# Vector engine scheduling: pipelined prompt top-k rounds, attention-head loop order, and the start of the output transposes

A Trainium2 kernel in raw Bass, reviewed for correctness before it was run.

## The reference

~~~python
import jax, jax.numpy as jnp
from jax import lax
import numpy as np
D_MODEL = 1024
BATCH = 1
SEQ = 512
DEPTH = 2
DEC_BATCH = 8
DEC_SEQ = 4
PAST_LEN = 2048
PAGE_SIZE = 128
N_HEADS = 8
N_KV_HEADS = 2
HEAD_DIM = D_MODEL // N_HEADS
KV_GROUP = N_HEADS // N_KV_HEADS
ROT_DIM = HEAD_DIM // 4
IDX_HEADS = 8
IDX_DIM = 64
IDX_ROT = IDX_DIM // 4
TOPK_MAX = 256
CONV_CH = D_MODEL
CONV_W = 3
D_FF = 4 * D_MODEL
N_META = 16
ROPE_THETA = 500000.0
QBLK = 128
LN_EPS = 1e-5
ALPHA = (2 * DEPTH) ** 0.25
BETA = (8 * DEPTH) ** -0.25
Q_W = N_HEADS * HEAD_DIM
KV_W = N_KV_HEADS * HEAD_DIM
IQ_W = IDX_HEADS * IDX_DIM
SPLITS = (Q_W, KV_W, KV_W, IQ_W, IDX_DIM, IDX_HEADS, CONV_CH, CONV_CH, CONV_CH, D_MODEL, D_MODEL)
P_TOTAL = Q_W + 2 * KV_W + IQ_W + IDX_DIM + IDX_HEADS + 3 * CONV_CH + 2 * D_MODEL
kernel_name = 'dsa_shortconv_gated_hybrid_step'
def _layernorm(x, g, b):
    xf = x.astype(jnp.float32)
    mu = jnp.mean(xf, axis=-1, keepdims=True)
    xc = xf - mu
    var = jnp.mean(jnp.square(xc), axis=-1, keepdims=True)
    y = xc * lax.rsqrt(var + LN_EPS) * g.astype(jnp.float32) + b.astype(jnp.float32)
    return y.astype(x.dtype)
def _rope(x, pos, rot):
    half = rot // 2
    inv = ROPE_THETA ** (-jnp.arange(half, dtype=jnp.float32) * 2.0 / rot)
    ang = pos.astype(jnp.float32)[:, None] * inv[None, :]
    ang = ang.reshape((1, pos.shape[0]) + (1,) * (x.ndim - 3) + (half,))
    cos = jnp.cos(ang).astype(x.dtype)
    sin = jnp.sin(ang).astype(x.dtype)
    x1 = x[..., :half]
    x2 = x[..., half:rot]
    return jnp.concatenate([x1 * cos - x2 * sin, x1 * sin + x2 * cos, x[..., rot:]], axis=-1)
def _project(x, w_in, pos):
    B, T = x.shape[0], x.shape[1]
    z = x @ w_in
    offs = []
    acc = 0
    for w in SPLITS[:-1]:
        acc += w
        offs.append(acc)
    q, k, v, qi, ki, wi, h, bg, cg, ga, gb = jnp.split(z, offs, axis=-1)
    q = _rope(q.reshape(B, T, N_HEADS, HEAD_DIM), pos, ROT_DIM)
    k = _rope(k.reshape(B, T, N_KV_HEADS, HEAD_DIM), pos, ROT_DIM)
    v = v.reshape(B, T, N_KV_HEADS, HEAD_DIM)
    qi = _rope(qi.reshape(B, T, IDX_HEADS, IDX_DIM), pos, IDX_ROT)
    ki = _rope(ki, pos, IDX_ROT)
    wi = wi * (IDX_HEADS ** -0.5)
    u = cg * h
    return q, k, v, qi, ki, wi, u, bg, ga, gb
def _index_scores(qi, ki, wi):
    s = jnp.einsum('bqhd,bld->bqhl', qi, ki).astype(jnp.float32) * (IDX_DIM ** -0.5)
    return jnp.einsum('bqhl,bqh->bql', jax.nn.relu(s), wi.astype(jnp.float32))
def _select(scores, qpos, topk):
    keypos = jnp.arange(scores.shape[-1])
    allowed = keypos[None, :] <= qpos[:, None]
    scores = jnp.where(allowed[None], scores, -jnp.inf)
    _, sel = lax.top_k(scores, topk)
    valid = sel <= qpos[None, :, None]
    return sel, valid
def _gathered_attention(q, kg, vg, valid):
    B, Q = q.shape[0], q.shape[1]
    qg = q.reshape(B, Q, N_KV_HEADS, KV_GROUP, HEAD_DIM)
    logits = jnp.einsum('bqngd,bqjnd->bqngj', qg, kg).astype(jnp.float32) * (HEAD_DIM ** -0.5)
    logits = jnp.where(valid[:, :, None, None, :], logits, -jnp.inf)
    p = jax.nn.softmax(logits, axis=-1).astype(vg.dtype)
    o = jnp.einsum('bqngj,bqjnd->bqngd', p, vg)
    return o.reshape(B, Q, N_HEADS * HEAD_DIM)
def _take_rows(rows, idx):
    return jax.vmap(lambda r, i: r[i])(rows, idx)
def _prompt_attention(q, k, v, qi, ki, wi, topk):
    B, T = q.shape[0], q.shape[1]
    nb = -(-T // QBLK)
    pad = nb * QBLK - T
    def blocks(a):
        a = jnp.pad(a, [(0, 0), (0, pad)] + [(0, 0)] * (a.ndim - 2))
        return a.reshape((B, nb, QBLK) + a.shape[2:]).swapaxes(0, 1)
    qpos = jnp.arange(nb * QBLK).reshape(nb, QBLK)
    def one(args):
        qb, qib, wib, pb = args
        sel, valid = _select(_index_scores(qib, ki, wib), pb, topk)
        return _gathered_attention(qb, _take_rows(k, sel), _take_rows(v, sel), valid)
    o = lax.map(one, (blocks(q), blocks(qi), blocks(wi), qpos))
    return o.swapaxes(0, 1).reshape(B, nb * QBLK, Q_W)[:, :T]
def _sample_attention(q, k_new, v_new, qi, ki_new, wi, pool_k, pool_v, pool_ki, page_table, topk):
    Bd, S = q.shape[0], q.shape[1]
    past = page_table.shape[1] * PAGE_SIZE
    ki_past = pool_ki[page_table].reshape(Bd, past, IDX_DIM)
    ki_all = jnp.concatenate([ki_past, ki_new], axis=1)
    qpos = past + jnp.arange(S)
    sel, valid = _select(_index_scores(qi, ki_all, wi), qpos, topk)
    is_past = (sel < past)[..., None, None]
    sp = jnp.minimum(sel, past - 1)
    phys = jnp.take_along_axis(page_table, (sp // PAGE_SIZE).reshape(Bd, -1), axis=1).reshape(sp.shape)
    off = sp % PAGE_SIZE
    sn = jnp.clip(sel - past, 0, S - 1)
    kg = jnp.where(is_past, pool_k[phys, off], _take_rows(k_new, sn))
    vg = jnp.where(is_past, pool_v[phys, off], _take_rows(v_new, sn))
    return _gathered_attention(q, kg, vg, valid)
def _short_conv(u, past, conv_w):
    T = u.shape[1]
    up = jnp.concatenate([past, u], axis=1)
    y = conv_w[0] * up[:, 0:T]
    for j in range(1, CONV_W):
        y = y + conv_w[j] * up[:, j:j + T]
    return y, up[:, -(CONV_W - 1):]
def _merge_and_ffn(x, attn, cy, bg, ga, gb, w_oa, w_ob, w_o, ln1_g, ln1_b, w_up, w_down, ln2_g, ln2_b):
    branch_a = attn @ w_oa
    branch_b = (bg * cy) @ w_ob
    mix = (jax.nn.sigmoid(ga) * branch_a + jax.nn.sigmoid(gb) * branch_b) @ w_o
    x = _layernorm(ALPHA * x + mix, ln1_g, ln1_b)
    hdn = jnp.square(jax.nn.relu(x @ w_up))
    return _layernorm(ALPHA * x + hdn @ w_down, ln2_g, ln2_b)
def setup_inputs(seed: int = 0) -> dict:
    key = jax.random.key(seed)
    ks = jax.random.split(key, 24)
    n_pages = PAST_LEN // PAGE_SIZE
    n_pool = (DEC_BATCH * n_pages * 5) // 4
    f32 = jnp.float32
    nrm = lambda k, s: jax.random.normal(k, s, f32)
    perm = jax.random.permutation(ks[0], n_pool)[:DEC_BATCH * n_pages]
    return {
        'x_prompt': nrm(ks[1], (BATCH, SEQ, D_MODEL)),
        'x_sample': nrm(ks[2], (DEC_BATCH, DEC_SEQ, D_MODEL)),
        'cache_k': nrm(ks[3], (DEPTH, n_pool, PAGE_SIZE, N_KV_HEADS, HEAD_DIM)),
        'cache_v': nrm(ks[4], (DEPTH, n_pool, PAGE_SIZE, N_KV_HEADS, HEAD_DIM)),
        'cache_idx_k': nrm(ks[5], (DEPTH, n_pool, PAGE_SIZE, IDX_DIM)),
        'state_conv': nrm(ks[6], (DEPTH, DEC_BATCH, CONV_W - 1, CONV_CH)),
        'page_table': perm.reshape(DEC_BATCH, n_pages).astype(jnp.int32),
        'meta_tokens': nrm(ks[7], (N_META, D_MODEL)),
        'w_in': nrm(ks[8], (DEPTH, D_MODEL, P_TOTAL)) * D_MODEL ** -0.5,
        'conv_w': nrm(ks[9], (DEPTH, CONV_W, CONV_CH)) * CONV_W ** -0.5,
        'w_attn_out': nrm(ks[10], (DEPTH, Q_W, D_MODEL)) * Q_W ** -0.5,
        'w_conv_out': nrm(ks[11], (DEPTH, CONV_CH, D_MODEL)) * CONV_CH ** -0.5,
        'w_o': nrm(ks[12], (DEPTH, D_MODEL, D_MODEL)) * (D_MODEL ** -0.5 * BETA),
        'ln1_g': 1.0 + 0.02 * nrm(ks[13], (DEPTH, D_MODEL)),
        'ln1_b': 0.02 * nrm(ks[14], (DEPTH, D_MODEL)),
        'w_up': nrm(ks[15], (DEPTH, D_MODEL, D_FF)) * D_MODEL ** -0.5,
        'w_down': nrm(ks[16], (DEPTH, D_FF, D_MODEL)) * (D_FF ** -0.5 * BETA),
        'ln2_g': 1.0 + 0.02 * nrm(ks[17], (DEPTH, D_MODEL)),
        'ln2_b': 0.02 * nrm(ks[18], (DEPTH, D_MODEL)),
    }
def reference(x_prompt, x_sample, cache_k, cache_v, cache_idx_k, state_conv, page_table, meta_tokens,
              w_in, conv_w, w_attn_out, w_conv_out, w_o, ln1_g, ln1_b, w_up, w_down, ln2_g, ln2_b):
    B = x_prompt.shape[0]
    S = x_sample.shape[1]
    past = page_table.shape[1] * PAGE_SIZE
    meta = jnp.broadcast_to(meta_tokens.astype(x_prompt.dtype)[None], (B, N_META, D_MODEL))
    xp = jnp.concatenate([meta, x_prompt], axis=1)
    xs = x_sample
    pos_p = jnp.arange(xp.shape[1])
    pos_s = past + jnp.arange(S)
    topk_p = min(TOPK_MAX, x_prompt.shape[1] // 4)
    topk_s = min(TOPK_MAX, (past + S) // 4)
    zero_past = jnp.zeros((B, CONV_W - 1, CONV_CH), xp.dtype)
    kp, vp, kip, cp, ksl, vsl, kisl, csl = [], [], [], [], [], [], [], []
    for l in range(DEPTH):
        lw = (w_attn_out[l], w_conv_out[l], w_o[l], ln1_g[l], ln1_b[l], w_up[l], w_down[l], ln2_g[l], ln2_b[l])
        q, k, v, qi, ki, wi, u, bg, ga, gb = _project(xp, w_in[l], pos_p)
        attn = _prompt_attention(q, k, v, qi, ki, wi, topk_p)
        cy, cstate = _short_conv(u, zero_past, conv_w[l])
        xp = _merge_and_ffn(xp, attn, cy, bg, ga, gb, *lw)
        kp.append(k)
        vp.append(v)
        kip.append(ki)
        cp.append(cstate)
        q, k, v, qi, ki, wi, u, bg, ga, gb = _project(xs, w_in[l], pos_s)
        attn = _sample_attention(q, k, v, qi, ki, wi, cache_k[l], cache_v[l], cache_idx_k[l], page_table, topk_s)
        cy, cstate = _short_conv(u, state_conv[l].astype(u.dtype), conv_w[l])
        xs = _merge_and_ffn(xs, attn, cy, bg, ga, gb, *lw)
        ksl.append(k)
        vsl.append(v)
        kisl.append(ki)
        csl.append(cstate)
    y_prompt = xp[:, N_META:]
    return (y_prompt, xs, jnp.stack(kp), jnp.stack(vp), jnp.stack(kip), jnp.stack(cp),
            jnp.stack(ksl), jnp.stack(vsl), jnp.stack(kisl), jnp.stack(csl))
_drawn_inputs = setup_inputs
def setup_inputs(seed=0):
    import zlib
    import numpy as np
    out = dict(_drawn_inputs(seed))
    spreads = {}
    factors = {}
    for name, (base, spread) in spreads.items():
        noise = np.random.default_rng([zlib.crc32(name.encode()), seed]).standard_normal(out[name].shape)
        drawn = base * np.exp(spread * noise) if base else spread * noise
        out[name] = __import__('jax').numpy.asarray(drawn.astype(out[name].dtype))
    for name, factor in factors.items():
        out[name] = (out[name] * factor).astype(out[name].dtype)
    return out
~~~

## The kernel before

This version passed the check below.

Parts that the change does not touch are left out, as marked.

~~~python
from contextlib import ExitStack, contextmanager
import concourse.bass as bass
from concourse import mybir
F32 = mybir.dt.float32
F32R = mybir.dt.float32r
BF16 = mybir.dt.bfloat16
I32 = mybir.dt.int32
U32 = mybir.dt.uint32
ACT = mybir.ActivationFunctionType
ALU = mybir.AluOpType
AX_X = mybir.AxisListType.X
P = 128
DM = 1024
KC = DM // P
DEPTH = 2
SEQ, N_META = 512, 16
RP = SEQ + N_META
NB, NS = 8, 4
RS = NB * NS
R = RP + RS
RH = R // 2
HEADS, KVH, HD = 8, 2, 128
GRP = HEADS // KVH
IH, ID = 8, 64
ROT, IDX_ROT = HD // 4, ID // 4
LAYER_LINKS, HEAD_LINKS = 378, 18
KV_W = KVH * HD
PAST, PAGE = 2048, 128
NPG = PAST // PAGE
TPP = PAST // P
KEYS_S = PAST + RS
TOPK_P, TOPK_S = SEQ // 4, 256
CW = 3
DFF = 4096
NG = DFF // DM
P_TOTAL = 7240
COL_Q, COL_K, COL_V, COL_QI, COL_KI = 0, 1024, 1280, 1536, 2048
COL_H, COL_BG, COL_CG, COL_GA, COL_GB = 2120, 3144, 4168, 5192, 6216
UE_W = 2 + RP + NB * (2 + NS)
ALPHA = float((2 * DEPTH) ** 0.25)
EPS = 1e-5
SC_HD = float(HD) ** -0.5
SC_WI = float(IH) ** -0.5 * float(ID) ** -0.5
NEG_KEY = -3.0e38
NEG_TAKEN = -3.3e38
NEG_CUT = -3.2e38
NEG_MASK = -1.0e30
TILES = [(0, 128), (128, 128), (256, 128), (384, 128), (512, 16), (528, 32)]
PTILES = TILES[:5]
KW = [min(c + 128, RP) for c, _ in PTILES]
USES = (73, 72)
QH, GA, GATES, CONV, AO, WO, MLP = -1, 0, 1, 5, 6, 7, 8
ORDER = (4, 0, 1, 2, 3)
def phase_use(s, ph):
    return (9, 8)[s] + 4 * ph
def gate_use(k, c):
    return k % 2, c * 2 + (phase_use(k % 2, GATES) + k // 2)
def keys(r):
    return (KW[r] + P - 1) // P
def apart(eng, started):
    eng.sem_inc(started, 1)
class Chain:
    def __init__(self, eng, sem, started):
        self.eng, self.sem, self.started, self.base, self.k = eng, sem, started, 0, 0
    def link(self, ins, alone=False):
        ins.then_inc(self.sem, 1)
        self.k += 1
        self.eng.wait_ge(self.sem, self.base + self.k)
        if alone:
            apart(self.eng, self.started)
    @contextmanager
    def fori(self, n, per):
        apart(self.eng, self.started)
        with self.eng.Fori(0, n) as i:
            base, k = self.base, self.k
            self.base, self.k = base + k + i * per, 0
            yield i
            assert self.k == per, (self.k, per)
        self.base, self.k = base, k + n * per
def trunk_program(nc, a):
    with ExitStack() as ctx:
        def sb(name, shape, dt):
            return ctx.enter_context(nc.sbuf_tensor(name, shape, dt))
        def arena(name, nbytes):
            off = (nc.sbuf_base + 31) // 32 * 32
            sb(name, [P, nbytes // 4], F32)
            return off
        def at(name, shape, dt, off):
            return nc.alloc_sbuf_tensor_at(name, shape, dt, offset=off)
        BIG = KC * R * 4
        X = sb("X", [P, KC, R], F32)
        off_axh, off_axl, off_ahh, off_ahl = (arena(n, BIG) for n in ("r_axh", "r_axl", "r_ahh", "r_ahl"))
        AXh, AXl = at("AXh", [P, KC, R], F32R, off_axh), at("AXl", [P, KC, R], F32R, off_axl)
        AHh, AHl = at("AHh", [P, KC, R], F32R, off_ahh), at("AHl", [P, KC, R], F32R, off_ahl)
        KVB = [[at(f"KVB{h}{b4}", [P, TPP // 2, KV_W], F32, (off_axh, off_axl, off_ahh, off_ahl)[2 * h + b4 // 2]
                   + b4 % 2 * (TPP // 2 * KV_W * 4)) for b4 in range(4)] for h in range(2)]
        IKB = [at(f"IKB{g}", [P, 4, TPP, ID], F32, o) for g, o in enumerate((off_ahh, off_ahl))]
        RELU_S = [at(f"RELU_S{g}", [P, KEYS_S], F32, o) for g, o in enumerate((off_ahh, off_ahl))]
        off_q = arena("r_q", BIG)
        Q = at("Q", [P, KC, R], F32, off_q)
        SD = at("SD", [P, R], F32, off_q)
        RSTD = at("RSTD", [P, R], F32, off_q + 4 * R)
        XS, SS = at("XS", [P, R], F32, off_q + 8 * R), at("SS", [P, R], F32, off_q + 12 * R)
        off_sg = arena("r_sg", BIG)
        SG = at("SG", [P, KC, R], F32, off_sg)
        QI = at("QI", [P, 4, R], F32, off_sg)
        QIl = at("QIl", [P, 4, R], F32R, off_sg)
        KIT = [at(f"KIT{i}", [P, 512], F32, off_sg + 4 * 4 * R + i * 2048) for i in range(4)]
        SQ = at("SQ", [P, KC, R], F32, off_sg)
        off_bb = arena("r_bb", BIG)
        BB = at("BB", [P, KC, R], F32, off_bb)
        TK, o = [None], off_bb
        for r in range(1, 5):
            TK.append(at(f"TK{r}", [P, KW[r]], F32, o))
            o += 4 * KW[r]
        KNS = [at(f"KNS{i}", [P, KV_W], F32, o + 1024 * i) for i in range(2)]
        RELU_P = [at(f"RELU_P{i}", [P, RP], F32, o + 2048 + 2112 * i) for i in range(2)]
        ROPE = at("ROPE", [P, R], F32, o + 2048 + 4224)
        KDh = at("KDh", [P, RP], F32R, o + 2048 + 4224 + 4 * R)
        off_u = arena("r_u", 14528)
        UE = at("UE", [P, UE_W], F32, off_u)
        CY = at("CY", [P, R], F32, off_u + 2336)
        ICOS, ISIN = at("ICOS", [P, R], F32, off_u), at("ISIN", [P, R], F32, off_u + 2240)
        QCOS, QSIN = at("QCOS", [32, R], F32, off_u + 4480), at("QSIN", [32, R], F32, off_u + 6720)
        KI, KD = at("KI", [P, R], F32, off_u + 8960), at("KD", [P, R], F32, off_u + 11200)
        KDl = at("KDl", [P, R], F32R, off_u + 11200)
        QS = at("QS", [P, NB, IH, NS], F32, off_u + 13440)
        QST = at("QST", [P, RP], F32, off_u + 4576)
        PP = [at(f"PP{i}", [P, RP], F32, off_u + 6688 + 2112 * i) for i in range(2)]
        PPT = [at(f"PPT{i}", [P, w], F32, off_u + 10912 + 2048 * i) for i, w in enumerate((512, 384))]
        MS = at("MS", [RS, KEYS_S], BF16, off_u)
        QP = at("QP", [P, NB, KVH, HEADS, NS], F32, off_u + 4160)
        KTR = [at(f"KTR{i}", [P, 512], F32, off_u + 6208 + 2048 * i) for i in range(4)]
        MT = [at(f"MT{i}", [P, R], F32, off_u + 2240 * i) for i in range(4)]
        NAT = [at(f"NAT{i}", [P, DM], F32, off_u + 4096 * i) for i in range(2)]
        ST = [sb(f"ST{s}", [P, KC, P], F32) for s in range(2)]
        WH = [sb(f"WH{s}", [P, KC, P], F32R) for s in range(2)]
        WL = [sb(f"WL{s}", [P, KC, P], F32R) for s in range(2)]
        KT = sb("KT", [P, KVH, R], F32)
        VN = sb("VN", [P, 6, KV_W], F32)
# ... lines 141 to 145 left out
        TKS = at("TKS", [RS, KEYS_S], F32, o)
        PS_S = at("PS_S", [P, KEYS_S], F32, off_m)
        O_S = at("O_S", [P, KV_W], F32, off_m + 8320)
        VT = at("VT", [P, KVH, R], F32, off_m)
        PALL = at("PALL", [P, P], F32, off_m + 1024)
        SCN = at("SCN", [P, P], F32, off_m + 2 * 4 * R)
        QIh = [at(f"QIh{c}", [P, RP], F32R, off_m + (8 * R + 4 * P + 4 * RP * c if c < 3 else 0)) for c in range(4)]
        SELF = at("SELF", [RS, 2, P], F32, off_m)
        off_w = arena("r_w", 6 * (ID + IH) * 4)
        WKN = at("WKN", [P, 6, ID + IH], F32, off_w)
        CSN = at("CSN", [P, 2, P], F32, off_w)
# ... lines 157 to 165 left out
        PTT = sb("PTT", [P, 112], F32)
        PL = sb("PL", [P, 56], F32)
        SCT = sb("SCT", [P, P], F32)
        CSO = sb("CSO", [P, 18, KC], F32)
        WIB = sb("WIB", [P, 2, RS], F32)
        PTB = sb("PTB", [P, NB], I32)
        SEG = sb("SEG", [P, 1], F32)
        IDX = sb("IDX", [P, NB], U32)
        IDXH = sb("IDXH", [P, 2, NB], U32)
        top = sb("top", [P, 4, 8], F32)
        st = sb("st", [P, 16], F32)
        stp = sb("stp", [P, 2, 4], F32)
        eps = sb("eps", [P, 1], F32)
        PS = [ctx.enter_context(nc.psum_tensor(f"PS{s}", [P, 2, 512], F32)) for s in range(2)]
        PB = ctx.enter_context(nc.psum_tensor("PB", [P, 4, 512], F32))
        def sem(name):
            return ctx.enter_context(nc.semaphore(name))
# ... lines 183 to 187 left out
        started = sem("started")
        a_ready = sem("a_ready")
        dve_own = sem("dve_own")
        const_in, x_in = sem("const_in"), [sem(f"x_in{i}") for i in range(2)]
# ... lines 192 to 216 left out
        xs_ready, ln_red, ln_hi = sem("xs_ready"), sem("ln_red"), sem("ln_hi")
        ln_sum, ln_dev, ln_sq, ln_var, ln_sd, ln_norm, ln_aff = (sem("ln_sum"), sem("ln_dev"), sem("ln_sq"),
                                                                sem("ln_var"), sem("ln_sd"), sem("ln_norm"), sem("ln_aff"))
        y_t, y_e, out_y = sem("y_t"), sem("y_e"), [sem(f"out_y{i}") for i in range(2)]
        block = ctx.enter_context(nc.Block())
# ... lines 222 to 231 left out
        def _(sp):
# ... lines 233 to 235 left out
            def wcol(v, l, col):
                return v[bass.ds(l, 1), :, :, bass.ds(col, P)].rearrange("o p c n -> (o p) c n")
            with nc.allow_non_contiguous_dma(reason="page ids, one word each"):
                for j in range(NPG):
# ... lines 240 to 294 left out
            for s in range(2):
                sp.wait_ge(loaded[s], 16 * (DEPTH * USES[s] + 1))
        @block.gpsimd
        def _(pool):
# ... lines 299 to 306 left out
            with pool.Fori(0, DEPTH) as l:
                pool.wait_ge(a_ready, l * 72 + 8)
                apart(pool, started)
                for n, t in (("c_icos", ICOS), ("c_isin", ISIN), ("c_qcos", QCOS), ("c_qsin", QSIN)):
# ... lines 311 to 324 left out
                for s in range(2):
                    rest(s, l * USES[s] + phase_use(s, CONV))
                def gather(g, h, rows):
                    for b4 in range(4):
                        b = 4 * g + b4
# ... lines 330 to 364 left out
        def _(pe):
            for s in range(2):
                pe.sem_inc(mm_done[s], 1)
            def unit(s, n, hi, lo, ready=None, first=True, last=True):
                pe.wait_ge(lo_done[s], n + 2)
                pe.wait_ge(evac_done[s], n + 1)
                for k in range(KC):
                    if ready is not None:
                        pe.wait_ge(a_ready, ready + k)
                    for x, y in ((WH[s], hi), (WL[s], hi), (WH[s], lo)):
                        for h in range(2):
# ... lines 376 to 391 left out
            with pe.Fori(0, DEPTH) as l:
# ... lines 393 to 497 left out
                for n in range(KVH):
                    apart(pe, started)
                    with pe.Fori(0, GRP) as i:
                        c = i + GRP * n
                        H = l * HEADS + c
# ... lines 503 to 529 left out
                        def p_values(i):
                            r = ORDER[i]
                            m = PTILES[r][1]
                            pe.wait_ge(pp_e, H * 5 + i + 1)
                            pe.wait_ge(op_e, H * 5 + i + 2)
# ... lines 535 to 577 left out
                for g in range(2):
# ... lines 579 to 593 left out
                    for q in range(8):
# ... lines 595 to 604 left out
                        if n == KVH - 1:
# ... lines 606 to 608 left out
                            pe.matmul(PB[:, c, :], selb[:, g, :], MS[:, 512 * c:512 * c + 512], start=False,
                                      stop=True).then_inc(ls_mm, 1)
                        if q == 3:
                            if g == 1:
                                pe.wait_ge(ot_e, l * 2 + 1)
                                apart(pe, started)
                            for b4 in range(4):
                                for m in range(KVH):
                                    pe.matmul(new_l[32 * b4:32 * b4 + 32, :],
                                              QP[:, 4 * g + b4, m].rearrange("p h s -> p (h s)"),
                                              KT[:, m, RP:R], start=(m == 0), stop=False)
                            pe.matmul(new_l, selb[:, g, :], MS[:, PAST:KEYS_S], start=False, stop=True).then_inc(ls_mm, 1)
                    def pt_transposes(c):
                        w, kn = (4, P) if c < 4 else (1, RS)
# ... lines 623 to 658 left out
                def layer_norm(j):
# ... lines 660 to 662 left out
                    for h in range(2):
                        pe.matmul(PS[0][:, h, 0:RH], ones[:, :], XS[:, RH * h:RH * h + RH],
                                  start=True, stop=True).then_inc(ln_sum, 1)
                    for h in range(2):
                        pe.wait_ge(ln_red, l * 4 + 2 * j + h + 1)
                        pe.matmul(PS[1][:, h, 0:RH], ones[:, :], SS[:, RH * h:RH * h + RH],
                                  start=True, stop=True).then_inc(ln_var, 1)
                layer_norm(0)
                pe.wait_ge(ln_sd, l * 4 + 2)
                apart(pe, started)
                with pe.Fori(0, NG) as g:
                    apart(pe, started)
                    with pe.Fori(0, 4) as i:
                        for s in range(2):
                            unit(s, l * USES[s] + g * 8 + i + phase_use(s, MLP), AXh, AXl,
                                 ready=l * 72 + 33 if s == 0 else None)
                    apart(pe, started)
                    with pe.Fori(0, 4) as i:
                        for s in range(2):
                            unit(s, l * USES[s] + g * 8 + i + phase_use(s, MLP + 1), AHh, AHl,
                                 ready=l * 72 + g * 8 + 41 if s == 0 else None)
                layer_norm(1)
                pe.wait_ge(ln_sd, l * 4 + 4)
            pe.wait_ge(a_ready, DEPTH * 72 + 8)
            for t, (c0, n) in enumerate([(16 + P * j, P) for j in range(4)] + [(RP, RS)]):
                if t >= 2:
                    pe.wait_ge(y_e, t - 1)
                for c in range(KC):
                    tr = pe.transpose(PS[t % 2][0:n, c // 4, P * (c % 4):P * (c % 4) + P], X[:, c, c0:c0 + n], ident[:, :])
                tr.then_inc(y_t, 1)
        @block.scalar
        def _(act):
            def high(s, n):
                act.wait_ge(loaded[s], n * 16 + 16)
                act.wait_ge(mm_done[s], n + 1)
                act.copy(WH[s][:, :, :], ST[s][:, :, :]).then_inc(hi_done[s], 1)
            def halves(dst):
                return dst.rearrange("p (h r) -> p h r", h=2)
            def evac(s, n, fn):
                high(s, n + 1)
                act.wait_ge(mm_done[s], n + 2)
                apart(act, started)
                fn().then_inc(evac_done[s], 1)
            for s in range(2):
                high(s, 0)
# ... lines 708 to 710 left out
            act.copy(selb[:, :, :], SELF[:, :, :])
            for t, (c0, n) in enumerate([(0, 16)] + [(16 + P * j, P) for j in range(4)] + [(RP, RS)]):
                act.wait_ge(setup_t, t + 1)
                for hb in range(2):
# ... lines 715 to 718 left out
            with act.Fori(0, DEPTH) as l:
                def use(s, n):
                    return l * USES[s] + n
                act.wait_ge(a_ready, l * 72 + 8)
                for s, n, dst in ((0, 0, QI[:, 0, :]), (1, 0, QI[:, 1, :]), (0, 1, QI[:, 2, :]), (1, 1, QI[:, 3, :]),
                                  (0, 2, KI[:, :]), (0, 3, KT[:, 0, :]), (1, 2, KT[:, 1, :]),
# ... lines 725 to 727 left out
                with act.Fori(0, 4) as i:
                    for s in range(2):
                        evac(s, l * USES[s] + i + phase_use(s, QH),
                             lambda: act.copy(halves(Q[:, bass.ds(i * 2 + s, 1), :].rearrange("p o r -> p (o r)")),
                                              PS[s][:, :, 0:RH]))
                act.wait_ge(ki_t, l + 1)
# ... lines 734 to 736 left out
                act.wait_ge(ki_e, l + 1)
                act.dma_start(a["o_ik"][bass.ds(l, 1), 0, 0:512, :].rearrange("o (t p) d -> (o p) t d", p=P),
                              WKN[:, 0:4, 0:ID]).then_inc(out_small, 16)
                act.dma_start(a["o_ik"][bass.ds(l, 1), 0, 512:RP, :].rearrange("o p d -> (o p) d"),
                              WKN[0:16, 4, 0:ID]).then_inc(out_small, 16)
                act.dma_start(a["o_iks"][bass.ds(l, 1)].rearrange("o b s d -> (o b s) d"),
                              WKN[0:RS, 5, 0:ID]).then_inc(out_small, 16)
                for t, (c0, n) in enumerate(TILES):
                    act.wait_ge(kv_t, l * 6 + t + 1)
                    if t >= 2:
# ... lines 747 to 751 left out
                    if t < 5:
                        kd = a["o_k"][bass.ds(l, 1), 0, c0:c0 + n].rearrange("o r h d -> (o r) (h d)")
                        vd = a["o_v"][bass.ds(l, 1), 0, c0:c0 + n].rearrange("o r h d -> (o r) (h d)")
                    else:
                        kd = a["o_ks"][bass.ds(l, 1)].rearrange("o b s h d -> (o b s) (h d)")
                        vd = a["o_vs"][bass.ds(l, 1)].rearrange("o b s h d -> (o b s) (h d)")
                    act.dma_start(kd, KNS[t % 2][0:n, :]).then_inc(out_k[t % 2], 16)
                    act.dma_start(vd, VN[0:n, t, :]).then_inc(out_v, 16)
                act.wait_ge(q_ready, l + 1)
                j = 0
                for r in range(1, 5):
                    n = PTILES[r][1]
                    for h in range(IH):
                        act.wait_ge(sc_mm, l * 32 + j + 1)
# ... lines 766 to 796 left out
                def minus_exp(s, n, dst, c):
                    evac(s, n, lambda: act.activation(halves(dst[:, bass.ds(c, 1), :].rearrange("p o r -> p (o r)")),
                                                      PS[s][:, :, 0:RH], ACT.Exp, scale=-1.0))
                apart(act, started)
# ... lines 801 to 810 left out
                with act.Fori(0, KC) as c:
                    H = l * HEADS + c
# ... lines 813 to 826 left out
                    def p_exp(i):
                        r = ORDER[i]
                        m = PTILES[r][1]
                        col = 512 * (0, 0, 1, 0, 1)[i]
                        act.wait_ge(lp_max, H * 5 + i + 1)
# ... lines 832 to 836 left out
                    def p_norm(i):
                        r = ORDER[i]
                        m = PTILES[r][1]
                        act.wait_ge(lp_inv, H * 5 + i + 1)
                        act.mul(PP[i % 2][0:m, 0:KW[r]], PP[i % 2][0:m, 0:KW[r]], stp[0:m, i % 2, 3:4]
                                ).then_inc(pp_norm, 1)
                    def p_out(i):
                        c0, m = PTILES[ORDER[i]]
                        act.wait_ge(op_mm, H * 5 + i + 3)
                        apart(act, started)
                        act.copy(Q[:, bass.ds(c, 1), c0:c0 + m].rearrange("p o r -> p (o r)"),
                                 PB[:, 3, 0:m]).then_inc(op_e, 1)
                    p_exp(0)
# ... lines 850 to 863 left out
                    p_norm(4)
                    act.copy(QST[:, :], Q[:, bass.ds((c + 1) % KC, 1), 0:RP].rearrange("p o r -> p (o r)")).then_inc(qst_done, 1)
                    p_out(2)
                    s, n = gate_n(3)
# ... lines 868 to 908 left out
                def layer_norm(j):
# ... lines 910 to 915 left out
                    for c in range(KC + 1):
                        if c < KC:
                            act.wait_ge(ln_norm, l * 16 + 8 * j + c + 1)
                            act.activation(X[:, c, :], X[:, c, :], ACT.Identity,
                                           bias=PL[:, 16 * j + 8 + c:16 * j + 9 + c]).then_inc(ln_aff, 1)
                        if c > 0:
                            act.wait_ge(ln_aff, l * 16 + 8 * j + c)
                            act.copy(AXh[:, c - 1, :], X[:, c - 1, :]).then_inc(ln_hi, 1)
                layer_norm(0)
                apart(act, started)
                with act.Fori(0, NG) as g:
                    apart(act, started)
                    with act.Fori(0, 4) as i:
                        for s in range(2):
                            n = l * USES[s] + g * 8 + i + phase_use(s, MLP)
                            high(s, n + 1)
                            act.wait_ge(mm_done[s], n + 2)
                            act.wait_ge(a_ready, l * 72 + g * 8 + i * 2 + s + 39)
                            act.activation(halves(MT[s][:, :]), PS[s][:, :, 0:RH], ACT.Relu).then_inc(relu_h, 1)
                    apart(act, started)
# ... lines 936 to 941 left out
                act.wait_ge(out_c, l * 32 + 32)
            for t, (c0, n) in enumerate([(16 + P * j, P) for j in range(4)] + [(RP, RS)]):
                act.wait_ge(y_t, t + 1)
                if t >= 2:
# ... lines 946 to 952 left out
            for i in range(2):
                act.wait_ge(out_k[i], DEPTH * 48)
        def apart_drain(eng):
            apart(eng, started)
            return eng.drain()
        @block.vector
        def _(dve):
# ... lines 960 to 976 left out
            def split(hi, lo, src):
                own.link(dve.tensor_copy(hi, src))
                dve.tensor_tensor(lo, src, hi.bitcast(F32), ALU.subtract).then_inc(a_ready, 1)
            def chunk(t, c):
                return t[:, bass.ds(c, 1), :].rearrange("p o r -> p (o r)")
            def halves(v):
                return v.rearrange("p (h r) -> p h r", h=2)
            with own.fori(KC, 1) as c:
                split(chunk(AXh, c), chunk(AXl, c), chunk(X, c))
            with own.fori(DEPTH, LAYER_LINKS) as l:
                def use(s, n):
                    return l * USES[s] + n
                def rope(v, cos, sin, mask, tmp):
# ... lines 990 to 993 left out
                    own.link(dve.tensor_tensor(v, v, tmp, ALU.add))
                own.link(dve.tensor_copy(PL[:, :], PTT[:, bass.ds(l * 56, 56)]))
                dve.wait_ge(tables_in, l * 64 + 64)
                for c in range(4):
# ... lines 998 to 1030 left out
                dve.wait_ge(wi_mm, l + 1)
                dve.tensor_copy(SCT[:, :], PB[:, 1, P:2 * P])
                for g in range(2):
                    e = dve.scalar_tensor_tensor(WIB[:, g, :], PB[:, 1, 0:RS], SC_WI, pick[:, g, :], ALU.mult, ALU.mult)
                e.then_inc(wib_ready, 1)
                j = 0
                for r in range(1, 5):
                    c0, n = PTILES[r]
                    for h in range(IH):
                        dve.wait_ge(sc_relu, l * 32 + j + 1)
                        if j > 0:
                            dve.wait_ge(sc_acc, l * 32 + j)
                        w = WKN[0:n, r, ID + h:ID + h + 1]
                        if h == 0:
                            e = dve.tensor_scalar(TK[r][0:n, :], RELU_P[j % 2][0:n, 0:KW[r]], w, None, ALU.mult)
                        else:
                            e = dve.scalar_tensor_tensor(TK[r][0:n, :], RELU_P[j % 2][0:n, 0:KW[r]], w, TK[r][0:n, :],
                                                         ALU.mult, ALU.add)
                        e.then_inc(sc_acc, 1)
                        j += 1
                dve.wait_ge(sc_acc, l * 32 + 32)
                def take_eight(rows):
                    for i, (tk, n) in enumerate(rows):
                        e = dve.max(top[0:n, i, :], tk)
                    own.link(e, alone=True)
                    for i, (tk, n) in enumerate(rows):
                        e = dve.match_replace(tk, top[0:n, i, :], tk, NEG_TAKEN)
                    own.link(e, alone=True)
                for r in range(1, 5):
                    n = PTILES[r][1]
                    e = dve.scalar_tensor_tensor(TK[r][0:n, P * r:P * r + n], caus[0:n, 0:n], NEG_KEY,
                                                 TK[r][0:n, P * r:P * r + n], ALU.mult, ALU.add)
                own.link(e)
                with own.fori(TOPK_P // 8, 2):
                    take_eight([(TK[r][0:PTILES[r][1], :], PTILES[r][1]) for r in range(1, 5)])
                dve.wait_ge(kv_e, l * 6 + 6)
                for r in range(1, 5):
                    n = PTILES[r][1]
                    e = dve.tensor_scalar(MP[r][0:n, :], TK[r][0:n, :], NEG_CUT, NEG_MASK, ALU.is_gt, ALU.mult)
                e.then_inc(mp_ready, 1)
                dve.wait_ge(w_mm, l + 1)
                dve.wait_ge(tks_past, l + 1)
                dve.scalar_tensor_tensor(TKS[:, PAST:KEYS_S], newok[:, :], NEG_KEY, PB[0:RS, 1, 0:RS],
                                         ALU.mult, ALU.add).then_inc(tks_ready, 1)
                dve.wait_ge(tks_ready, l + 1)
                dve.memset(UE[:, 0:2], 0.0).then_inc(ue_init, 1)
                past_t = UE[:, 2 + RP:UE_W].rearrange("p (b t) -> p b t", t=6)
                state = SCT[:, :].rearrange("p (b t c) -> p b t c", b=NB, c=KC)
                with own.fori(KC, HEAD_LINKS) as c:
                    H = l * HEADS + c
                    def gate_n(k):
                        s, u = gate_use(k, c)
                        return s, l * USES[s] + u
                    def p_max(i):
                        r = ORDER[i]
                        m = PTILES[r][1]
                        col = 512 * (0, 0, 1, 0, 1)[i]
                        dve.wait_ge(lp_mm, H * 5 + i + 1)
                        dve.wait_ge(lp_exp, H * 5 + i + (2 if i == 0 else 1))
                        own.link(dve.tensor_reduce(
                            stp[0:m, i % 2, 2:3],
                            PB[0:m].rearrange("p b k -> p (b k)")[:, col:col + KW[r]], AX_X, ALU.max))
                        dve.tensor_scalar(stp[0:m, i % 2, 0:1], stp[0:m, i % 2, 2:3], -SC_HD, None, ALU.mult
                                          ).then_inc(lp_max, 1)
                    def p_inv(i):
                        m = PTILES[ORDER[i]][1]
                        dve.wait_ge(lp_exp, H * 5 + i + 3)
                        dve.reciprocal(stp[0:m, i % 2, 3:4], stp[0:m, i % 2, 1:2]).then_inc(lp_inv, 1)
                    def p_turned(i):
                        r = ORDER[i]
                        m = PTILES[r][1]
                        full = (KW[r] // P) * m
                        dve.wait_ge(pp_t, H * 5 + i + 3)
                        dve.wait_ge(op_mm, H * 5 + i + (2 if i == 0 else 1))
                        if KW[r] % P:
                            dve.tensor_copy(PPT[i % 2][0:KW[r] % P, full:full + m], PB[0:KW[r] % P, 2, full:full + m])
                        dve.tensor_copy(PPT[i % 2][:, 0:full], PB[:, 2, 0:full]).then_inc(pp_e, 1)
                    def s_top():
                        own.link(dve.max(top[0:RS, 0, :], TKS[:, :]), alone=True)
                    def s_take():
                        own.link(dve.match_replace(TKS[:, :], top[0:RS, 0, :], TKS[:, :], NEG_TAKEN), alone=True)
                    def gate_c():
                        s, n = gate_n(1)
                        dve.wait_ge(evac_done[gate_n(0)[0]], gate_n(0)[1] + 2)
                        dve.wait_ge(mm_done[s], n + 2)
                        for u, z in ((UE[:, 2:2 + RH], PS[s][:, 0, 0:RH]),
                                     (UE[:, 2 + RH:2 + RP], PS[s][:, 1, 0:RP - RH]),
                                     (past_t[:, :, 2:6], PS[s][:, 1, RP - RH:RH].rearrange("p (b t) -> p b t", t=NS))):
                            e = dve.tensor_tensor(u, z, u, ALU.mult)
                        e.then_inc(evac_done[s], 1)
                        dve.wait_ge(evac_done[s], n + 2)
                        dve.tensor_copy(CSO[:, 16:18, bass.ds(c, 1)].rearrange("p t o -> p (t o)"), UE[:, RP:RP + 2])
                        dve.tensor_copy(CSO[:, 0:16, bass.ds(c, 1)].rearrange("p (b t) o -> p b (t o)", t=2),
                                        past_t[:, :, 4:6])
                    def short_conv():
                        w = [PL[:, bass.ds(c + (32 + KC * t), 1)] for t in range(CW)]
                        cys = CY[:, RP:R].rearrange("p (b t) -> p b t", t=NS)
                        dve.tensor_scalar(CY[:, 0:RP], UE[:, 0:RP], w[0], None, ALU.mult)
                        own.link(dve.tensor_scalar(cys, past_t[:, :, 0:NS], w[0], None, ALU.mult))
                        for t in range(1, CW):
                            dve.scalar_tensor_tensor(CY[:, 0:RP], UE[:, t:t + RP], w[t], CY[:, 0:RP], ALU.mult, ALU.add)
                            own.link(dve.scalar_tensor_tensor(cys, past_t[:, :, t:t + NS], w[t], cys, ALU.mult, ALU.add))
                    def gate_b():
                        s, n = gate_n(2)
                        dve.wait_ge(mm_done[s], n + 2)
                        dve.tensor_tensor(halves(CY[:, :]), PS[s][:, :, 0:RH], halves(CY[:, :]), ALU.mult
                                          ).then_inc(evac_done[s], 1)
                        dve.wait_ge(evac_done[s], n + 2)
                        split(chunk(AHh, c), chunk(AHl, c), CY[:, :])
                    own.link(dve.tensor_copy(past_t[:, :, 0:2],
                                             state[:, :, :, bass.ds(c, 1)].rearrange("p b t o -> p b (t o)")))
                    p_max(0)
                    s_top()
                    p_inv(0)
                    s_take()
                    p_turned(0)
                    p_max(1)
                    p_max(2)
                    p_inv(1)
                    p_inv(2)
                    s_top()
                    s_take()
                    p_turned(1)
                    p_max(3)
                    p_turned(2)
                    gate_c()
                    p_inv(3)
                    s_top()
                    short_conv()
                    apart(dve, started)
                    s_take()
                    p_max(4)
                    p_turned(3)
                    p_inv(4)
                    gate_b()
                    p_turned(4)
# ... lines 1167 to 1176 left out
                def sigmoid(v):
                    own.link(dve.tensor_scalar(v, v, 1.0, None, ALU.add), alone=True)
                    own.link(dve.reciprocal(v, v))
                with own.fori(4, 4) as i:
                    for s in range(2):
                        sigmoid(chunk(BB, i * 2 + s))
# ... lines 1183 to 1192 left out
                def split_heads(c0, c1):
                    with own.fori(c1 - c0, 1) as c:
                        hi, lo, q = (chunk(t, c + c0)[:, 0:RP] for t in (AXh, AXl, Q))
                        own.link(dve.tensor_copy(hi, q))
                        dve.tensor_tensor(lo, q, hi.bitcast(F32), ALU.subtract)
                for g in range(2):
# ... lines 1199 to 1234 left out
                    if g == 0:
                        with own.fori(4, 2) as c:
                            sigmoid(chunk(SG, c))
                split_heads(3, KC)
                dve.wait_ge(ot_e, l * 2 + 2)
                own.link(dve.tensor_copy(AXh[:, :, RP:R], Q[:, :, RP:R]))
                dve.tensor_tensor(AXl[:, :, RP:R], Q[:, :, RP:R], AXh[:, :, RP:R].bitcast(F32), ALU.subtract
                                  ).then_inc(a_ready, KC)
                with own.fori(4, 2 * 2) as i:
                    for s in range(2):
                        n = l * USES[s] + i + phase_use(s, AO)
# ... lines 1246 to 1251 left out
                own.link(dve.memset(XS[:, :], 0.0))
                with own.fori(4, 2) as i:
                    for s in range(2):
                        n = l * USES[s] + i + phase_use(s, WO)
# ... lines 1256 to 1261 left out
                def layer_norm(j):
# ... lines 1263 to 1275 left out
                    for c in range(KC + 2):
# ... lines 1277 to 1279 left out
                        if c > 1:
                            dve.wait_ge(ln_hi, l * 16 + 8 * j + c - 1)
                            dve.tensor_tensor(AXl[:, c - 2, :], X[:, c - 2, :], AXh[:, c - 2, :].bitcast(F32),
                                              ALU.subtract).then_inc(a_ready, 1)
                layer_norm(0)
                dve.wait_ge(a_ready, l * 72 + 40)
                own.link(dve.tensor_scalar(X[:, :, :].rearrange("p c r -> p (c r)"), X[:, :, :].rearrange("p c r -> p (c r)"),
                                           ALPHA, None, ALU.mult))
                with own.fori(NG, 4 * 2 * 1 + 1 + 4 * 2 * 1) as g:
                    with own.fori(4, 2 * 1) as i:
                        for s in range(2):
                            n = l * USES[s] + g * 8 + i + phase_use(s, MLP)
                            dve.wait_ge(relu_h, l * 32 + g * 8 + i * 2 + s + 1)
                            dve.scalar_tensor_tensor(halves(MT[2 + s][:, :]), PS[s][:, :, 0:RH], 0.0, halves(MT[s][:, :]),
                                                     ALU.max, ALU.mult).then_inc(evac_done[s], 1)
                            dve.wait_ge(evac_done[s], n + 2)
                            split(chunk(AHh, i * 2 + s), chunk(AHl, i * 2 + s), MT[2 + s][:, :])
                    own.link(dve.memset(XS[:, :], 0.0))
                    with own.fori(4, 2 * 1) as i:
                        for s in range(2):
                            n = l * USES[s] + g * 8 + i + phase_use(s, MLP + 1)
# ... lines 1301 to 1309 left out
def constants():
    import numpy as np
    f = np.float32
    pos = np.concatenate([np.arange(RP), np.tile(PAST + np.arange(NS), NB)]).astype(f)
# ... lines 1314 to 1342 left out
_INS = ["x_prompt", "x_sample", "cache_k", "cache_v", "cache_idx_k", "state_conv", "page_table", "meta_tokens",
        "w_in", "conv_w", "w_attn_out", "w_conv_out", "w_o", "ln1_g", "ln1_b", "w_up", "w_down", "ln2_g", "ln2_b"]
_OUTS = [("o_y", (1, SEQ, DM)), ("o_ys", (NB, NS, DM)), ("o_k", (DEPTH, 1, RP, KVH, HD)), ("o_v", (DEPTH, 1, RP, KVH, HD)),
         ("o_ik", (DEPTH, 1, RP, ID)), ("o_c", (DEPTH, 1, CW - 1, DM)), ("o_ks", (DEPTH, NB, NS, KVH, HD)),
         ("o_vs", (DEPTH, NB, NS, KVH, HD)), ("o_iks", (DEPTH, NB, NS, ID)), ("o_cs", (DEPTH, NB, CW - 1, DM))]
def kernel(**inputs):
# ... lines 1349 to 1356 left out
    for name, v in data.items():
        arrays[f"in_{name}_dram"] = v
        aps[name] = nc.dram_tensor(f"in_{name}_dram", v.shape, _mybir.dt.from_np(v.dtype), kind="ExternalInput").ap()
    for name, shape in _OUTS:
        aps[name] = nc.dram_tensor(f"{name}_dram", shape, F32, kind="ExternalOutput").ap()
# ... lines 1362 to 1365 left out
~~~

## The change

The prompt top-k loop should no longer drain the Vector engine after each group of four `max` or four `match_replace` instructions. Each instruction is counted on the engine's own semaphore and waits only for the instruction four places earlier, which is the one it depends on. In the head loop the conv-state copy moves next to its consumer, and `p_inv(0)` is issued ahead of the sample top-k step so that the Scalar engine gets its reciprocal sooner. The final transposes start when the last layer norm has written X, without waiting for a hi/lo split that nobody reads.

~~~diff
--- before.py
+++ after.py
@@ -22,9 +22,9 @@
 HEADS, KVH, HD = 8, 2, 128
 GRP = HEADS // KVH
 IH, ID = 8, 64
 ROT, IDX_ROT = HD // 4, ID // 4
-LAYER_LINKS, HEAD_LINKS = 378, 18
+LAYER_LINKS, HEAD_LINKS = 474, 18
 KV_W = KVH * HD
 PAST, PAGE = 2048, 128
 NPG = PAST // PAGE
 TPP = PAST // P
@@ -67,8 +67,14 @@
         self.k += 1
         self.eng.wait_ge(self.sem, self.base + self.k)
         if alone:
             apart(self.eng, self.started)
+    def wait(self, behind=0):
+        self.eng.wait_ge(self.sem, self.base + self.k - behind)
+        apart(self.eng, self.started)
+    def count(self, ins):
+        ins.then_inc(self.sem, 1)
+        self.k += 1
     @contextmanager
     def fori(self, n, per):
         apart(self.eng, self.started)
         with self.eng.Fori(0, n) as i:
@@ -682,9 +688,9 @@
                             unit(s, l * USES[s] + g * 8 + i + phase_use(s, MLP + 1), AHh, AHl,
                                  ready=l * 72 + g * 8 + 41 if s == 0 else None)
                 layer_norm(1)
                 pe.wait_ge(ln_sd, l * 4 + 4)
-            pe.wait_ge(a_ready, DEPTH * 72 + 8)
+            pe.wait_ge(ln_aff, DEPTH * 2 * KC)
             for t, (c0, n) in enumerate([(16 + P * j, P) for j in range(4)] + [(RP, RS)]):
                 if t >= 2:
                     pe.wait_ge(y_e, t - 1)
                 for c in range(KC):
@@ -1048,22 +1054,23 @@
                                                          ALU.mult, ALU.add)
                         e.then_inc(sc_acc, 1)
                         j += 1
                 dve.wait_ge(sc_acc, l * 32 + 32)
-                def take_eight(rows):
-                    for i, (tk, n) in enumerate(rows):
-                        e = dve.max(top[0:n, i, :], tk)
-                    own.link(e, alone=True)
-                    for i, (tk, n) in enumerate(rows):
-                        e = dve.match_replace(tk, top[0:n, i, :], tk, NEG_TAKEN)
-                    own.link(e, alone=True)
                 for r in range(1, 5):
                     n = PTILES[r][1]
                     e = dve.scalar_tensor_tensor(TK[r][0:n, P * r:P * r + n], caus[0:n, 0:n], NEG_KEY,
                                                  TK[r][0:n, P * r:P * r + n], ALU.mult, ALU.add)
                 own.link(e)
-                with own.fori(TOPK_P // 8, 2):
-                    take_eight([(TK[r][0:PTILES[r][1], :], PTILES[r][1]) for r in range(1, 5)])
+                with own.fori(TOPK_P // 8, 8):
+                    for r in range(1, 5):
+                        n = PTILES[r][1]
+                        own.wait(behind=3)
+                        own.count(dve.max(top[0:n, r - 1, :], TK[r][0:n, :]))
+                    for r in range(1, 5):
+                        n = PTILES[r][1]
+                        own.wait(behind=3)
+                        own.count(dve.match_replace(TK[r][0:n, :], top[0:n, r - 1, :], TK[r][0:n, :], NEG_TAKEN))
+                own.wait()
                 dve.wait_ge(kv_e, l * 6 + 6)
                 for r in range(1, 5):
                     n = PTILES[r][1]
                     e = dve.tensor_scalar(MP[r][0:n, :], TK[r][0:n, :], NEG_CUT, NEG_MASK, ALU.is_gt, ALU.mult)
@@ -1121,8 +1128,10 @@
                         dve.wait_ge(evac_done[s], n + 2)
                         dve.tensor_copy(CSO[:, 16:18, bass.ds(c, 1)].rearrange("p t o -> p (t o)"), UE[:, RP:RP + 2])
                         dve.tensor_copy(CSO[:, 0:16, bass.ds(c, 1)].rearrange("p (b t) o -> p b (t o)", t=2),
                                         past_t[:, :, 4:6])
+                        own.link(dve.tensor_copy(past_t[:, :, 0:2],
+                                                 state[:, :, :, bass.ds(c, 1)].rearrange("p b t o -> p b (t o)")))
                     def short_conv():
                         w = [PL[:, bass.ds(c + (32 + KC * t), 1)] for t in range(CW)]
                         cys = CY[:, RP:R].rearrange("p (b t) -> p b t", t=NS)
                         dve.tensor_scalar(CY[:, 0:RP], UE[:, 0:RP], w[0], None, ALU.mult)
@@ -1136,13 +1145,11 @@
                         dve.tensor_tensor(halves(CY[:, :]), PS[s][:, :, 0:RH], halves(CY[:, :]), ALU.mult
                                           ).then_inc(evac_done[s], 1)
                         dve.wait_ge(evac_done[s], n + 2)
                         split(chunk(AHh, c), chunk(AHl, c), CY[:, :])
-                    own.link(dve.tensor_copy(past_t[:, :, 0:2],
-                                             state[:, :, :, bass.ds(c, 1)].rearrange("p b t o -> p b (t o)")))
                     p_max(0)
+                    p_inv(0)
                     s_top()
-                    p_inv(0)
                     s_take()
                     p_turned(0)
                     p_max(1)
                     p_max(2)
~~~

## The check

The check is the build for the chip, then a run in the instruction-level simulator with its race detector on. The run must end, and the outputs must be finite and agree with the reference within bounds. The ways it can end:

A. it passes
B. a data race: two accesses to the same memory (SBUF, PSUM or DRAM) that nothing orders, a PSUM bank conflict among them
C. a semaphore race: a wait that different increments can meet, or an increment or clear that is not ordered with a wait and can change what the wait sees
D. deadlock or hang: instructions wait on each other for ever, whether the build finds the cycle, the simulator stops, or the run times out
E. NaN or inf turns up in an output or on the way
F. wrong values: finite, but they differ from the reference by more than the check allows
G. a read of memory that was never written or still holds another tile's data, or an access out of bounds
H. the build refuses the kernel: no space, an operand or instruction that the hardware rules do not allow, or a check of the builder such as low-precision accumulation
I. the chip stops the program with an error

## The review, before the run

**Pipelined top-k, the riskiest part.** Number the counts in trip i from 8i. The four `max` bring the semaphore to 8i+1..8i+4, and the four `match_replace` to 8i+5..8i+8.
- `max` of row tile r runs with k = r-1 and waits for 8i+r-4. That is the count of the previous trip's `match_replace` on the same r (8(i-1)+4+r). This covers the read of `TK[r]` and the reuse of `top[0:n, r - 1, :]`.
- `match_replace` of r runs with k = 3+r and waits for 8i+r, which is this trip's `max` of r.
- - In trip 0 the `max` waits are at or below the value that `own.link(e)` has already met after the causal mask.
- The closing `own.wait()` waits for all 128 counts before `MP` is built from `TK` and before `s_top` reuses `top`.

All increments of this semaphore come from one in-order engine. The old code already relied on that order, since it counted only the last of four instructions. Instructions now in flight together touch different `TK[r]` and different slots of `top`. `wait` puts `apart` after every wait, as `alone=True` did.

**Link counts.** The loop goes from 16×2 to 16×8, which is +96, and 378+96 = 474. A head loses one link at its top and gains one in `gate_c`, so `HEAD_LINKS` stays 18. The asserts in `fori` agree. `self.base + self.k - behind` is an expression minus an int, a form already used in `l * 16 + 8 * j + c - 1`. The base is well above 3.

**Moved state copy.** `past_t[:, :, 0:2]` is read only by `short_conv`, which follows `gate_c`, and the link waits for the copy.
- `gate_c` multiplies columns 2:6 and copies out 4:6, so neither touches 0:2.
- The previous head's `short_conv` reads ended in links.
- The Scalar engine's write of h for this head is behind the `evac_done` wait of gate 0.
- Its next write needs gate 0 of head c+1. The matmul unit for that waits until gate 2 of head c is evacuated on the same slot, and `gate_b` does that after `short_conv`.
- `SCT` is written once per layer, long before, with many waits in between.

**Head start without the old link.** `p_max(0)` writes `stp[..., 0, 2:3]`, last read by the previous head's `p_max(4)`. The link in `gate_b`'s `split` lies between them. The Scalar engine's read of `stp[..., 0, 0:1]` in the previous head's `p_exp(4)` is covered by `lp_exp` at H*5+2.

**`p_inv(0)` before `s_top`.** It waits for `lp_exp` ≥ H*5+3, the exp that `lp_max` from `p_max(0)` releases. `s_top` and `s_take` signal no other engine, so moving them creates no cycle. The reciprocal overwrites `stp[..., 3:4]` of the previous head's tile 4. `p_norm(4)` reads that before the next `p_exp(0)` in Scalar program order. `s_top` then `s_take` back to back already occurs later in the head.

**Final transposes.** `ln_aff` rises 8 times per layer norm, with two norms per layer and two layers, so 32 = `DEPTH * 2 * KC`. The 32nd increment follows the last write to X. What remains is the `AXh` copy and the `AXl` subtraction, which only read X.
- PS[0] and PS[1] were last read for the norm's mean and variance. Vector reads precede `ln_norm`, which the Scalar engine waits for before `ln_aff`. Scalar reads precede `ln_aff`, and the Tensor engine also waits for `ln_sd`.
- `NAT` overlays `MT`, whose Vector reads also precede `ln_norm`.
- The late `AXl` writes lie in another arena.

**Numerics and rules.** Arithmetic and selection order within each row are unchanged. Operands start at partition 0. No new uninitialised read appears.

The least trusted place is `own.wait(behind=3)`, because it depends on counted completions in Vector order. The numbers close it.

A 0.92, B 0.03, C 0.015, D 0.01, E 0.003, F 0.007, G 0.005, H 0.008, I 0.002.

Forecast: A

## The result

The version passed the check.

## Which parts matter

Each of these was run through the same check:

- the change without its part at lines 686 to 686 (from `pe.wait_ge(a_ready, DEPTH * 72 + 8)`) of the kernel before: passed the check

## Why

**Pipelined top-k.** The four row tiles form four independent chains through `TK[r]` and `top[0:n, r - 1, :]`. Within a chain each instruction must see its predecessor complete.

- `own.wait(behind=3)` waits for `self.base + self.k - behind`. In trip i, with the loop's starting count taken as 0, `max` of r runs at k = r-1 and waits for 8i+r-4. That is the count of the previous trip's `match_replace` on r, 8(i-1)+4+r.
- `match_replace` of r runs at k = 3+r and waits for 8i+r, the count of this trip's `max` of r.
- In trip 0 the `max` waits reach at most the starting count, which `own.link(e)` has already waited for.
- After 16 trips `own.wait()` asks for all 128 counts before the `MP` instructions read `TK` and before the head loop's `s_top` reuses `top`.

The Trainium skill's page "VectorE: DVE Perf Modes" says that the drain between Vector instructions does not make a same-engine read-after-write safe. It names a semaphore as one remedy for the stale reads it measured, and one intervening Vector instruction as another. The waits are what orders these accesses in the code; how far silicon needs them at this distance is not shown. A wait one count looser (`behind=4`) would let `match_replace` of r start when the counts reach only `max` of r-1 (for r = 1, only the count from before this trip). That would be an unordered read of `top` (not run).

**Link totals.** 16 × 2 becomes 16 × 8, so 378 + 96 = 474 in `LAYER_LINKS`. A head loses one link at its top and gains one in `gate_c`, so 18 stands. `assert self.k == per` would stop the build if either number were stale (not run).

**State copy in `gate_c`.** It writes `past_t[:, :, 0:2]`. The gate multiplies columns 2:6 and copies out 4:6, so they are disjoint. `short_conv` follows in program order and reads columns 0:2; `own.link` waits for the copy first. The previous head's printed reads of columns 0:2 all sit in instructions passed to `own.link` in `short_conv`. Placing the copy after `short_conv` would have given every head after the first in a layer the previous head's state (not run).

**Loss of the link at the head's top.** The next write of `stp[0:m, 0, 2:3]` is `p_max(0)`. Its previous reader, in `p_max(4)`, is ahead of the link in `gate_b`'s `split`, which waits for a later count of the same in-order engine.

**`p_inv(0)` before `s_top()`.** It waits for `lp_exp` at H*5+3. `p_exp(0)` waits for `lp_max`, which `p_max(0)` raises earlier in Vector order. `s_top` and `s_take` raise only `own`'s semaphore, for the Vector engine itself, and `started`, on which no printed line waits. Nothing waits in a circle. Issued before `p_max(0)`, the same call would have stopped the Vector engine for ever (not run).

**Final transposes.** `.then_inc(ln_aff, 1)` runs KC = 8 times per norm, with two norms per layer and two layers: 32 = `DEPTH * 2 * KC`. The 32nd increment rides on the last write of X. The copy into `AXh` and the subtraction into `AXl` that follow only read X, as the transposes do. A wait for `DEPTH * KC` would already be met after the first layer (not run).

The run with the old `pe.wait_ge(a_ready, DEPTH * 72 + 8)` kept in place of the new wait also passed. The rest of the change therefore stands without the new wait, and with it the check still holds.

The evidence does not settle how much time is saved, nor whether each wait is the loosest that works. The norm's PSUM reads before `ln_norm` lie in lines left out; for them the pass is the evidence.

## On a chip

The pass says nothing about time gained, and no chip run is shown. The new loop rests on the Vector engine taking its instructions in order, which the Trainium skill's page "TensorE: Matmul & The Clock Gate" supports by calling that queue strict FIFO. It also rests on the counts coming back in that order, which the kernel assumes. How the closer overlap of `max` and `match_replace` behaves on silicon is not shown.

## The review in hindsight

The forecast was right. The deciding step was writing each wait of the new loop as a number, 8i+r-4 and 8i+r, and matching it to the count of the one instruction it depends on. The review did not stop at "four places earlier" but also checked the first trip, the closing `own.wait()` and the link totals.

It then asked what the removed link at the head's top had ordered, found `stp`, and closed it with the link in `gate_b`'s `split`. For the transposes it counted 32 `ln_aff` increments and asked which work was now concurrent.

A few supporting statements, such as "Vector reads precede `ln_norm`", depend partly on lines left out and were stated without that reservation. That did not affect the result.

## What to carry to other kernels

When a drain after each group is replaced by a wait a fixed distance behind, write the awaited count for each instruction and match it to its true predecessor, including the first trip and the code after the loop. When a linked instruction moves, ask what else its wait ordered at the old place and recount the link totals. When a wait moves to an earlier event, list the work that becomes concurrent, check that it only reads the shared buffer, and check that nothing still uses the memory which the work started early writes. In-order issue on one Vector queue is not enough for a read after a write; the skill's Vector page reports stale reads between consecutive instructions with no semaphore between them.
